# A change to a kernel

A Trainium2 kernel in Tile. Each change is traced through the code before it is run; then its result is given, and at the end why.

## The inputs

From the reference program:

~~~python
D_MODEL = 1024
BATCH = 1
SEQ = 512
DEPTH = 1
SSD_D_INNER = 1024
SSD_HEAD_DIM = 64
SSD_HEADS = SSD_D_INNER // SSD_HEAD_DIM
SSD_GROUPS = 2
SSD_STATE = 128
SSD_CONV = 4
SSD_CHUNK = 128
SSD_CONV_DIM = SSD_D_INNER + 2 * SSD_GROUPS * SSD_STATE
ATTN_HEAD_DIM = 128
ATTN_HEADS_PER_GROUP = 4
DILATED_GROUPS = ((128, 1), (512, 4), (2048, 16))
ATTN_HEADS = ATTN_HEADS_PER_GROUP * len(DILATED_GROUPS)
ATTN_WIDTH = ATTN_HEADS * ATTN_HEAD_DIM
ATTN_OUT_WIDTH = ATTN_HEADS_PER_GROUP * ATTN_HEAD_DIM
POOL_WINDOWS = (2, 4, 8, 16)
POOL_WIDTH = 1024
POOL_GROUP_WIDTH = POOL_WIDTH // len(POOL_WINDOWS)
N_BRANCHES = 3
D_FF = 4 * D_MODEL
EPS = 1e-6
IN_SIZES = (SSD_D_INNER, SSD_CONV_DIM, SSD_HEADS, ATTN_WIDTH, ATTN_WIDTH, ATTN_WIDTH, POOL_WIDTH, N_BRANCHES * D_MODEL)
IN_WIDTH = SSD_D_INNER + SSD_CONV_DIM + SSD_HEADS + 3 * ATTN_WIDTH + POOL_WIDTH + N_BRANCHES * D_MODEL
kernel_name = "hybrid_ssd_dilattn_pool_gated"
_drawn_inputs = setup_inputs
def setup_inputs(seed: int = 0) -> dict:
    key = jax.random.key(seed)
    ks = jax.random.split(key, 24)
    n = jax.random.normal
    L, D = DEPTH, D_MODEL
    u01 = jax.random.uniform(ks[9], (L, SSD_HEADS))
    dt0 = jnp.exp(u01 * (math.log(0.1) - math.log(0.001)) + math.log(0.001))
    return {
        "x": n(ks[0], (BATCH, SEQ, D), jnp.float32),
        "c": n(ks[1], (BATCH, D), jnp.float32),
        "w_ada": n(ks[2], (L, D, 6 * D)) * D ** -0.5,
        "b_ada": n(ks[3], (L, 6 * D)) * 0.01,
        "norm1_w": 1.0 + 0.05 * n(ks[4], (L, D)),
        "norm2_w": 1.0 + 0.05 * n(ks[5], (L, D)),
        "w_in": n(ks[6], (L, D, IN_WIDTH)) * D ** -0.5,
        "conv_w": n(ks[7], (L, SSD_CONV, SSD_CONV_DIM)) * SSD_CONV ** -0.5,
        "conv_b": n(ks[8], (L, SSD_CONV_DIM)) * 0.01,
        "dt_bias": dt0 + jnp.log(-jnp.expm1(-dt0)),
        "a_log": jnp.log(jax.random.uniform(ks[10], (L, SSD_HEADS), minval=1.0, maxval=16.0)),
        "d_skip": 1.0 + 0.05 * n(ks[11], (L, SSD_HEADS)),
        "ssd_norm_w": 1.0 + 0.05 * n(ks[12], (L, SSD_D_INNER)),
        "w_ssd_out": n(ks[13], (L, SSD_D_INNER, D)) * SSD_D_INNER ** -0.5,
        "q_norm_w": 1.0 + 0.05 * n(ks[14], (L, ATTN_HEAD_DIM)),
        "k_norm_w": 1.0 + 0.05 * n(ks[15], (L, ATTN_HEAD_DIM)),
        "w_attn_out": n(ks[16], (L, ATTN_OUT_WIDTH, D)) * ATTN_OUT_WIDTH ** -0.5,
        "w_pool_mix": n(ks[17], (L, len(POOL_WINDOWS), POOL_GROUP_WIDTH, POOL_GROUP_WIDTH)) * POOL_GROUP_WIDTH ** -0.5,
        "pool_scale": 1.0 + 0.05 * n(ks[18], (L, POOL_WIDTH)),
        "w_pool_out": n(ks[19], (L, POOL_WIDTH, D)) * POOL_WIDTH ** -0.5,
        "w_out": n(ks[20], (L, D, D)) * D ** -0.5,
        "w_ff1": n(ks[21], (L, D, D_FF)) * D ** -0.5,
        "w_ff2": n(ks[22], (L, D_FF, D)) * D_FF ** -0.5,
    }
def setup_inputs(seed=0):
    import zlib
    import numpy as np
    out = dict(_drawn_inputs(seed))
    spreads = {}
    factors = {'b_ada': 3.101,
     'conv_b': 8.0,
     'd_skip': 7.707,
     'ssd_norm_w': 3.972,
     'q_norm_w': 8.0,
     'k_norm_w': 8.0,
     'pool_scale': 3.813}
    for name, (base, spread) in spreads.items():
        noise = np.random.default_rng([zlib.crc32(name.encode()), seed]).standard_normal(out[name].shape)
        drawn = base * np.exp(spread * noise) if base else spread * noise
        out[name] = __import__('jax').numpy.asarray(drawn.astype(out[name].dtype))
    for name, factor in factors.items():
        out[name] = (out[name] * factor).astype(out[name].dtype)
    return out
~~~

## The kernel

This version passes the check below. Parts that the changes do not touch are left out, as marked.

~~~python
import math
from contextlib import ExitStack
import numpy as np
import concourse.bass as bass
import concourse.tile as tile
from concourse import mybir
from concourse._compat import with_exitstack
F32 = mybir.dt.float32
F32R = mybir.dt.float32r
AF = mybir.ActivationFunctionType
ALU = mybir.AluOpType
PSUM = bass.MemoryType.PSUM
AX = mybir.AxisListType.X
P = 128
D = 1024
T = 512
EPS = 1e-6
MASKED = -1.0e30
WINDOWS = (2, 4, 8, 16)
NBLK = 49
WARM = (7, 2, 8, 5, 7)
AHEAD = 300
SOON = 200
def _alibi_slopes(n):
    def pow2(k):
        start = 2.0 ** (-8.0 / k)
        return [start ** (i + 1) for i in range(k)]
    c = 2 ** math.floor(math.log2(n))
    s = pow2(n) if c == n else pow2(c) + pow2(2 * c)[0::2][: n - c]
    return np.sort(np.asarray(s, np.float32))[::-1].copy()
def _layout():
    off, at = {}, 0
    for name, width in (("ident", P), ("tri", P), ("edge", 64), ("mjb", 4), ("mpr", 4),
                        ("al0", 1024), ("al1", 512), ("al2", 512), ("toNat", 512), ("toMod", 512)):
        off[name] = (at, width)
        at += width
    return off, at
COFF, NCONST = _layout()
def _constants():
    m = np.zeros((P, NCONST), np.float32)
    def put(name, a):
        at, width = COFF[name]
        a = np.asarray(a, np.float32).reshape(a.shape[0], -1)
        assert a.shape[1] == width
        m[: a.shape[0], at : at + width] = a
# ... lines 46 to 48 left out
    edge = np.ones((4, 16), np.float32)
    for gi, w in enumerate(WINDOWS):
        t = np.arange(w)
        edge[gi, :w] = w / (t + 1.0)
    put("edge", np.tile(edge.reshape(1, -1), (P, 1)))
# ... lines 54 to 72 left out
NVCOLS = _at
Z, XS, BCC, Q, K, VV, U, GS, GA, GP = 0, 2, 4, 5, 8, 11, 14, 16, 18, 20
@with_exitstack
def kernel_body(ctx: ExitStack, tc: tile.TileContext, a: dict, out: bass.AP, dbg=None):
    nc = tc.nc
    cpool = ctx.enter_context(tc.tile_pool(name="cpool", bufs=1))
    sm = ctx.enter_context(tc.tile_pool(name="sm", bufs=1))
    raws = ctx.enter_context(tc.tile_pool(name="raws", bufs=4))
    wsp = ctx.enter_context(tc.tile_pool(name="wsp", bufs=3))
    exp = ctx.enter_context(tc.tile_pool(name="exp", bufs=1))
    gp = ctx.enter_context(tc.tile_pool(name="gp", bufs=1))
    dp = ctx.enter_context(tc.tile_pool(name="dp", bufs=1, space=bass.MemoryType.DRAM))
    pp = ctx.enter_context(tc.tile_pool(name="pp", bufs=1, space=PSUM))
    cnt = [0]
    def uid(s):
        cnt[0] += 1
        return f"{s}_{cnt[0]}"
    class Slots:
        def __init__(self, pool, prefix, n):
            self.pool, self.prefix = pool, prefix
            self.idle, self.used = list(range(n)), {}
        def take(self, name, dt):
            i = self.idle.pop(0)
            t = self.pool.tile([P, T], dt, tag=f"{self.prefix}{i}", name=uid(name), bufs=1)
            self.used[id(t)] = (i, t)
            return t
        def free(self, t):
            self.idle.append(self.used.pop(id(t))[0])
    sb, banks = Slots(gp, "b", NBLK), Slots(pp, "p", 8)
    def blk(name, dt=F32):
        return sb.take(name, dt)
    def free(*ts):
        for t in ts:
            for slots in (sb, banks):
                if id(t) in slots.used:
                    slots.free(t)
    def doubles(name, tags=("L0", "L1", "N0", "N1")):
        ts = [exp.tile([P, 2, T], F32R, tag=tag, name=uid(name)) for tag in tags]
        return [t[:, i, :] for t in ts for i in range(2)]
    def small(shape, name, bufs=1, dt=F32):
        return sm.tile(shape, dt, tag=name, name=uid(name), bufs=bufs)
    def psm(name="m"):
        return banks.take("ps" + name, F32)
    def acc():
        return psm("acc")
    def show(name, ap):
        if dbg is not None:
            dbg(name, ap)
    mm = nc.tensor.matmul
    V, S = nc.vector, nc.scalar
    ncut = COFF["al0"][0]
    cst = cpool.tile([P, ncut + 48], F32, name="cst")
    def C(name):
        at, width = COFF[name]
        return cst[:, at : at + width]
    def table(name):
        at, width = COFF[name]
        t = [blk(name) for _ in range(width // T)]
        for i, x in enumerate(t):
            nc.gpsimd.dma_start(x, a["const"][:, at + i * T : at + (i + 1) * T])
        return t
# ... lines 134 to 141 left out
    def vc(name, i=0, n=1):
        return vec[:, VCOLS[name][0] + i : VCOLS[name][0] + i + n]
    cw = vc("conv_w", 0, 48).rearrange("p (j n) -> p j n", j=4)
    def rsqrt_small(ss, n, name):
        var, rt, y, t = (small([P, ss.shape[1]], name + x, 2) for x in "vryt")
        S.activation(rt, ss, AF.Sqrt, scale=1.0 / n, bias=epsc)
        V.tensor_scalar(var, ss, 1.0 / n, EPS, ALU.mult, ALU.add)
        V.reciprocal(y, rt)
        V.tensor_tensor(t, y, y, ALU.mult)
        V.scalar_tensor_tensor(t, t, -0.5, var, ALU.mult, ALU.mult)
        V.scalar_tensor_tensor(y, t, 1.5, y, ALU.add, ALU.mult)
        return y
    def token_rsqrt(sums, n, name):
        nb = sums.shape[1] // P
        sp = psm(name)
        for b in range(nb):
            mm(sp[:, b : b + 1], lhsT=sums[:, b * P : (b + 1) * P], rhs=ones[:, 0:1], start=True, stop=True)
        ss = small([P, 4], name, 2)[:, :nb]
        V.tensor_copy(ss, sp[:, :nb])
        free(sp)
        return rsqrt_small(ss, n, name + str(nb))
    def spread(r, nb, name):
        rp = psm(name)
        for b in range(nb):
            dg = small([P, P], "diag", 2)
            V.tensor_scalar(dg, ident, r[:, b : b + 1], None, ALU.mult)
            mm(rp[:, b * P : (b + 1) * P], lhsT=ones, rhs=dg, start=True, stop=True)
        return rp
    def add_square(sums, x):
        if sums is None:
            sums = blk("sums")
            S.activation(sums, x, AF.Square)
        else:
            sq = blk("sq")
            S.activation(sq, x, AF.Square)
            V.tensor_tensor(sums, sums, sq, ALU.add)
            free(sq)
        return sums
    modv = small([P, 4, 8], "modv")
    rows, loaded = [(part, k) for part in (2, 3, 4, 5) for k in range(8)], []
    def ada_piece():
        if len(loaded) == 2 or not rows:
            part, k, wa = loaded.pop(0)
            d = small([P, 2], "dot", 4)
            for i in range(2):
                V.scalar_tensor_tensor(wa[i], wa[i], 1.0, crow[i], ALU.mult, ALU.mult, accum_out=d[:, i : i + 1])
            free(*wa)
            V.scalar_tensor_tensor(modv[:, part - 2, k : k + 1], d[:, 0:1], d[:, 1:2], vc("b_ada", part * 8 + k), ALU.add, ALU.add)
        if rows:
            part, k = rows.pop(0)
            wa = [blk("wa") for _ in range(2)]
            for i in range(2):
# ... lines 194 to 197 left out
    def tick():
        fs = side[:1] + background[: st.get("pace", 0)]
        del side[:1], background[: st.get("pace", 0)]
        if not fs:
            return
        with tc.issue_after(edges[0].ins), tc.issue_after(edges[1].ins):
            for f in fs:
                f()
    def flush():
        while side:
            side.pop(0)()
    def wsplit_add(raw, src):
        wh = wsp.tile([P, 2, T], F32R, tag="wh", name=uid("wh"))
        wl = wsp.tile([P, 2, T], F32R, tag="wl", name=uid("wl"))
        S.copy(wh, raw)
        edges[0] = S.mul(wl, wh.bitcast(F32), -1.0)
        nc.gpsimd.dma_start(wl, src, accum_op=ALU.add)
        return wh, wl
    def wsplit(raw, shape):
        wh = wsp.tile(shape, F32R, tag="wh", name=uid("wh"))
        wl = wsp.tile(shape, F32R, tag="wl", name=uid("wl"))
        edges[:] = S.copy(wh, raw), V.tensor_tensor(wl, raw, wh.bitcast(F32), ALU.subtract)
        return wh, wl
    def wstream(w, nk, ch, k0=0, ahead=None):
        for kp in range(nk // 2):
            with tc.high_priority(offset=AHEAD if ahead is None else ahead):
                raw = raws.tile([P, 2, T], F32, tag="raw", name=uid("raw"))
                nc.sync.dma_start(raw, w[ch, k0 // 2 + kp])
                if st.get("adds"):
                    wh, wl = wsplit_add(raw, w[ch, k0 // 2 + kp])
                else:
                    wh, wl = wsplit(raw, [P, 2, T])
            for i in range(2):
                yield 2 * kp + i, wh[:, i, :], wl[:, i, :]
            tick()
    def mm3(ps, wh, wl, xh, xl, first, last):
        mm(ps, lhsT=wh, rhs=xl, start=first, stop=False)
        mm(ps, lhsT=wh, rhs=xh, start=False, stop=False)
        mm(ps, lhsT=wl, rhs=xh, start=False, stop=last)
    def gemm_feat(w, nk, ch, ah, al, k0=0):
        ps = [acc() for _ in range(4)]
        for k, wh, wl in wstream(w, nk, ch, k0):
            for j in range(4):
                cs = slice(j * P, (j + 1) * P)
                mm3(ps[j], wh[:, cs], wl[:, cs], ah[k], al[k], k == 0, k == nk - 1)
        return ps
    def toks(t, mod):
        return t.rearrange("p (j r) -> p r j" if mod else "p (r j) -> p r j", r=4)
    def gemm_tok(w, nk, ch, ah, al, ahead=None):
        ps = [acc() for _ in range(4)]
        for k, wh, wl in wstream(w, nk, ch, 0, ahead):
            th, tl = toks(ah[k], False), toks(al[k], False)
            for j in range(4):
                mm3(ps[j], th[:, j, :], tl[:, j, :], wh, wl, k == 0, k == nk - 1)
        return ps
    def split(x, name):
        h, l = blk(name + "h", F32R), blk(name + "l", F32R)
        S.copy(h, x)
        V.tensor_tensor(l, x, h.bitcast(F32), ALU.subtract)
        return h, l
    def evac(ps, name, func=AF.Copy):
        with tc.high_priority(offset=SOON):
            xs = [blk(name) for _ in ps]
            for x, p in zip(xs, ps):
                if func is AF.Copy:
                    S.copy(x, p)
                else:
                    S.activation(x, p, func)
        free(*ps)
        return xs
    w_in = a["w_in"]
    E = mybir.EngineType
    with tc.manual_schedule(engines={E.DVE, E.Activation, E.PE, E.SP}):
# ... lines 271 to 274 left out
        def w_load(k):
            for ch in (Q, K):
                wt[ch, k] = blk("wst")
                nc.sync.dma_start(wt[ch, k], w_in[ch, k // 2][:, k % 2, :])
        homes = {"r": (raws, "raw"), "h": (wsp, "wh"), "l": (wsp, "wl")}
        def ada_whole(part, k):
            pool, tag = homes["rrrhlhlrrrhlhlhl"[2 * k + 1 - part]]
            w = pool.tile([P, 2, T], F32, tag=tag, name=uid("wada"))
            src = a["w_ada"][part * 8 + k].rearrange("p (i t) -> p i t", i=2)
            if k:
                nc.sync.dma_start(w, src)
            else:
                for i in range(2):
                    nc.sync.dma_start(w[:, i, :], src[:, i, :])
            return w
# ... lines 290 to 303 left out
        def dot_half(k, i, half, d):
            x = wa[i][:, half, :]
            V.scalar_tensor_tensor(x, x, vc("norm1_w", k) if i == 0 else 1.0, crow[half], ALU.mult, ALU.mult, accum_out=d)
        def dot(k, i, d):
            V.scalar_tensor_tensor(wa[i], wa[i], vc("norm1_w", k) if i == 0 else 1.0, crow2, ALU.mult, ALU.mult, accum_out=d)
        wparts = {}
        def w_high(ch, k):
            wparts[ch, k] = blk("wsh", F32R), blk("wsl", F32R)
            S.copy(wparts[ch, k][0], wt[ch, k])
        def w_low(ch, k):
            wh, wl = wparts[ch, k]
            V.tensor_tensor(wl, wt[ch, k], wh.bitcast(F32), ALU.subtract)
            free(wt[ch, k])
        wps = psm("warm")
        def warm(n):
            for _ in range(n):
                mm(wps[:, :P], lhsT=ones, rhs=ones, start=True, stop=True)
        sp = psm("sx")
        def square_sums(s, first=False, last=False):
            for b in range(4):
                mm(sp[:, b : b + 1], lhsT=s[:, b * P : (b + 1) * P], rhs=ones[:, 0:1], start=first and b == 0, stop=last and b == 3, skip_group_check=True)
        sq = []
        def square(k):
            sq.append(blk("sq"))
            S.activation(sq[k], xT[k], AF.Square)
        def add(i, j):
            V.tensor_tensor(sq[j], sq[i], sq[j], ALU.add)
            free(sq[i])
# ... lines 332 to 365 left out
        warm(WARM[3])
        rp = psm("rx")
        dg = [small([P, P], f"diag{b}") for b in range(4)]
        for b in range(4):
            if b == 0:
                V.tensor_scalar(dg[b], ident, r[:, b : b + 1], None, ALU.mult)
            else:
                S.mul(dg[b], ident, r[:, b : b + 1])
            mm(rp[:, b * P : (b + 1) * P], lhsT=ones, rhs=dg[b], start=True, stop=True)
        warm(WARM[4])
        w_high(Q, 0)
# ... lines 377 to 380 left out
        hh = [cpool.tile([P, T], F32R, name=f"hh{k}", tag=f"hh{k}") for k in range(8)]
        hl = [cpool.tile([P, T], F32R, name=f"hl{k}", tag=f"hl{k}") for k in range(8)]
        rh = doubles("rh")
        rl = [blk(f"rl{k}", F32R) for k in range(8)]
        us = {}
        def by_residue(part, k):
            return S.copy(toks((rh, rl)[part][k], False), toks((hh, hl)[part][k], True).bitcast(F32))
        def normed(k, R, ts=slice(0, T)):
            if k not in us:
                us[k] = blk("u1")
            V.tensor_tensor(us[k][:, ts], xT[k][:, ts], R[:, ts], ALU.mult)
        def modulate(k, o, ts=slice(0, T)):
            S.activation(o[:, ts], us[k][:, ts], AF.Identity, bias=A1[k][:, 1:2], scale=A1[k][:, 0:1])
        def low(k):
            u = us.pop(k)
            i = V.tensor_tensor(hl[k], u, hh[k].bitcast(F32), ALU.subtract)
            free(u, xT[k])
            return i
        ha, hb = slice(0, T // 2), slice(T // 2, T)
        normed(0, rp, ha)
        for i in range(2):
            V.scalar_tensor_tensor(A1[0][:, i : i + 1], d0[:, i : i + 1], pre[:, 0, i : i + 1], d1[:, i : i + 1], ALU.add, ALU.add)
        modulate(0, hh[0], ha)
        normed(0, rp, hb)
        modulate(0, hh[0], hb)
        S.copy(R1, rp)
        free(rp, wps)
        qkw = small([P, 1], "qkw")
        qps = [acc() for _ in range(4)]
        kps = [acc() for _ in range(4)]
        for k in range(8):
            modulate(k, us[k])
            w_low(Q, k)
            w_low(K, k)
# ... lines 415 to 433 left out
            def products(ch, ps, t, w, first=False, last=False):
                for j in range(4):
                    mm(ps[j], lhsT=t[:, j, :], rhs=w, start=first, stop=last)
# ... lines 437 to 449 left out
    def take(ps, name):
        xs, ss = evac(ps, name), small([P, 16], "ss" + name, 2)
        for tb in range(4):
            sq = blk("sq")
            S.activation(sq, xs[tb], AF.Square)
            V.tensor_reduce(ss[:, tb * 4 : tb * 4 + 4], sq.rearrange("p (h e) -> p h e", h=4), AX, ALU.add)
            free(sq)
        return xs, rsqrt_small(ss, P, "r" + name)
    def take_k(ps):
        ks, rk = take(ps, "k")
        for tb in range(4):
            kv = ks[tb].rearrange("p (h e) -> p h e", h=4)
            with tc.high_priority(offset=SOON):
                V.tensor_tensor(kv, kv, rk[:, tb * 4 : tb * 4 + 4].unsqueeze(2).broadcast_to([P, 4, P]), ALU.mult)
        return ks
    def take_v(ps):
        return evac(ps, "v")
    def prob_ap(pt, gi, b):
        if gi == 0:
            n = P if b == 0 else 2 * P
            return pt[b // 2][:, (b % 2 + 1) * 2 * P - n : (b % 2 + 1) * 2 * P]
        return pt[0][:, b * P : (b + 1) * P]
    def scores(gi, qs, rq, ks):
        mx, zs = small([P, 16], f"mx{gi}"), small([P, 16], f"zs{gi}")
        nmx = small([P, 16], "nmx", 2)
        nkey = 2 * P if gi == 0 else P
        pr, turned, tab = [], {}, []
        def turn(h):
# ... lines 478 to 481 left out
            tp = psm("qT")
            for tb in range(4):
                nc.tensor.transpose(tp[:, tb * P : (tb + 1) * P], qs[tb][:, hs], ident)
            S.copy(qT, tp)
            free(tp)
            tp = psm("kT")
            for tb in range(4):
                nc.tensor.transpose(tp[:, tb * P : (tb + 1) * P], ks[tb][:, hs], ident)
            S.activation(kT, tp, AF.Copy, scale=qkw)
            free(tp)
            if h == 3:
                free(*qs, *ks)
            turned[h] = qT, kT
        def score(h):
            qT, kT = turned.pop(h)
            mxh = mx[:, h * 4 : h * 4 + 4]
            al = tab[h * nkey // T][:, h * nkey % T : h * nkey % T + nkey]
# ... lines 499 to 523 left out
        def piece(h):
            def go():
                if h < 4:
                    turn(h)
                if h > 0:
                    score(h - 1)
            return go
# ... lines 531 to 533 left out
    def exchange(src, mask, sel, name):
        ps = psm(name)
        sv = src.rearrange("p s (h i) -> p (s h) i", i=4)
        mk = C(mask).unsqueeze(1).broadcast_to([P, 8, 4])
        for i in range(4):
            t = small([P, 8, 4], "exch", 4)
            V.tensor_tensor(t, sv[:, :, i : i + 1].broadcast_to([P, 8, 4]), mk, ALU.mult)
            mm(ps[:, :32], lhsT=sel[:, i * P : (i + 1) * P], rhs=t.rearrange("p x j -> p (x j)"), start=(i == 0), stop=(i == 3))
        r = small([P, 2, 16], name)
        V.tensor_copy(r.rearrange("p s x -> p (s x)"), ps[:, :32])
        free(ps, sel)
        return r
    def weight(mine, other, name):
        M, e, f, t = (small([P, 16], name + x) for x in "Mefz")
        V.tensor_tensor(M, mine[:, 0, :], other[:, 0, :], ALU.max)
        V.tensor_tensor(e, mine[:, 0, :], M, ALU.subtract)
        V.tensor_tensor(f, other[:, 0, :], M, ALU.subtract)
        S.activation(e, e, AF.Exp)
        S.activation(f, f, AF.Exp)
# ... lines 553 to 558 left out
    def joint(stats):
# ... lines 560 to 562 left out
        V.tensor_tensor(m12[:, 0, :], m1, m2, ALU.max)
        V.tensor_tensor(d1, m1, m12[:, 0, :], ALU.subtract)
        V.tensor_tensor(d2, m2, m12[:, 0, :], ALU.subtract)
        S.activation(d1, d1, AF.Exp)
        S.activation(d2, d2, AF.Exp)
# ... lines 568 to 579 left out
    def attn_turn(h, probs, fs):
        res = []
        for gi in range(3):
# ... lines 583 to 586 left out
            pT = [blk("pT") for _ in pt]
            for half in range(len(pt)):
                tp = psm("pT")
                lo = P if (gi == 0 and half == 0) else 0
# ... lines 591 to 596 left out
    def attn_out(h, pTs, vals):
# ... lines 598 to 615 left out
        with tc.high_priority(offset=SOON):
            st["edges"] = S.copy(oh[h], op), V.tensor_tensor(ol[h], op, oh[h].bitcast(F32), ALU.subtract)
        free(op)
    halves = ta, tb = slice(0, T // 2), slice(T // 2, T)
    def input_sums(xh, xl):
        tq, tmp = [], []
        def piece(k):
            def go():
# ... lines 624 to 627 left out
                V.tensor_tensor(t2, xh[k + 4].bitcast(F32), xl[k + 4].bitcast(F32), ALU.add)
                V.tensor_tensor(x[:, ta], t1[:, tb], t1[:, ta], ALU.subtract)
                V.tensor_tensor(x[:, tb], t2[:, tb], x[:, ta], ALU.subtract)
                V.tensor_tensor(y[:, ta], t2[:, tb], t1[:, tb], ALU.subtract)
                V.tensor_tensor(y[:, tb], t2[:, ta], x[:, tb], ALU.subtract)
                tq.append((split(x, "tx"), split(y, "ty")))
                if k == 3:
# ... lines 635 to 637 left out
    def seven_products(w, ch, xh, xl, tq, last=False, sums_late=False):
        L, N, H = [], [], []
        in_b = lambda row, ts: lambda k: (xh[4 * row + k][:, ts], xl[4 * row + k][:, ts])
        in_t = lambda n: lambda k: tuple(t[:, halves[n % 2]] for t in tq[k][n // 2])
        quarters = lambda t: t.rearrange("p i (n c) -> p (i n) c", n=2)
        lo, hi = ta, tb
        with tc.high_priority(offset=AHEAD):
            for m in range(2):
                L.append(exp.tile([P, 2, T], F32, tag=f"L{m}", name=uid("rawl")))
                H.append(raws.tile([P, 2, T], F32, tag="raw", name=uid("raw")))
                nc.sync.dma_start(L[m], w[ch, m])
                nc.sync.dma_start(H[m], w[ch, 2 + m])
            def parts(srcs):
                wh = wsp.tile([P, 2, T], F32R, tag="wh", name=uid("wh"))
                wl = wsp.tile([P, 2, T], F32R, tag="wl", name=uid("wl"))
                outs = [(wh, wl)] if len(srcs) == 1 else [(quarters(wh)[:, 2 * m : 2 * m + 2, :], quarters(wl)[:, 2 * m : 2 * m + 2, :]) for m in range(2)]
                for x, (h, l) in zip(srcs, outs):
                    S.copy(h, x)
                    V.tensor_tensor(l, x, h.bitcast(F32), ALU.subtract)
                return wh, wl
            a00 = parts([L[m][:, :, lo] for m in range(2)])
            for m in range(2):
                n = exp.tile([P, 2, T], F32, tag=f"N{m}", name=uid("wsum"))
                V.tensor_tensor(n[:, :, lo], L[m][:, :, hi], H[m][:, :, hi], ALU.add)
                V.tensor_tensor(L[m][:, :, hi], L[m][:, :, lo], L[m][:, :, hi], ALU.subtract)
                V.tensor_tensor(n[:, :, hi], n[:, :, lo], L[m][:, :, lo], ALU.subtract)
                V.tensor_tensor(L[m][:, :, lo], H[m][:, :, lo], n[:, :, hi], ALU.subtract)
                N.append(n)
        def pair(p, cols):
            return [tuple(t[:, i, cols] for t in p) for i in range(2)]
        def quarter(p):
            return [tuple(quarters(t)[:, i, :] for t in p) for i in range(4)]
        def product(ps, k0, ws, b, first=False):
            for k, (wh, wl) in enumerate(ws, k0):
                bh, bl = b(k)
                for j in range(2):
                    o, cs = ps[:, j * 256 : j * 256 + 256], slice(j * P, (j + 1) * P)
                    for n, (x, y) in enumerate(((wh, bl), (wh, bh), (wl, bh))):
                        mm(o, lhsT=x[:, cs], rhs=y, start=first and k == 0 and j == 0 and n == 0, stop=k == 3 and n == 2, skip_group_check=True)
        def keep(ps):
            with tc.high_priority(offset=SOON):
                t = blk("keep")
                S.copy(t, ps)
            return t
        def add(j0, ts, x, y):
            with tc.high_priority(offset=SOON):
                for j in range(2):
                    c = slice(j * 256, j * 256 + 256)
                    V.tensor_tensor(rs[j0 + j][:, ts], x[:, c], y[:, c], ALU.add)
            free(x, y)
        X, Z = acc(), acc()
        product(X, 0, quarter(a00), in_b(0, ta), first=True)
        p1 = keep(X)
        def first_quarter():
            rs.extend(blk("r") for _ in range(4))
            with tc.high_priority(offset=AHEAD):
                a01 = parts([H[m][:, :, lo] for m in range(2)])
            Y = acc()
            product(Y, 0, quarter(a01), in_b(1, ta), first=True)
            add(0, ta, Y, p1)
        rs = []
        if sums_late:
# ... lines 700 to 714 left out
        for m in range(2):
# ... lines 716 to 718 left out
            if m == 1:
                u3 = keep(X)
            product(Z, 2 * m, pair(s43, lo), in_b(1, tb))
            tick()
        add(0, tb, Z, u2)
        add(2, tb, u3, p5)
        with tc.high_priority(offset=AHEAD):
            a11 = parts([H[m][:, :, hi] for m in range(2)])
        product(X, 0, quarter(a11), in_t(3))
        with tc.high_priority(offset=SOON):
            for j in range(2):
                S.copy(rs[2 + j][:, ta], X[:, j * 256 : j * 256 + 256])
        free(X)
        if last:
# ... lines 733 to 736 left out
    def gate(c, ch, tq=None, last=False):
        if tq is None:
            return evac(gemm_feat(w_in, 8, c + ch, hh, hl), "sg", AF.Sigmoid)
        rs = seven_products(w_in, c + ch, hh, hl, tq, last, c == GS)
        for r in rs:
            S.activation(r, r, AF.Sigmoid)
        return rs
# ... lines 744 to 764 left out
    def ssd_steps():
# ... lines 766 to 772 left out
        with tc.high_priority(offset=SOON):
            S.copy(wd[:, :, :16], wdt)
            V.tensor_tensor(wd[:, :, 16:], wdt, wd[:, :, :16].bitcast(F32), ALU.subtract)
        yield
        dps = psm("dt")
# ... lines 778 to 820 left out
        S.activation(dec, cps[:, 64:128], AF.Exp, scale=-1.0)
        V.tensor_tensor(dst, pc, cps[:, 64:128], ALU.subtract)
        free(cps)
        S.activation(dst, dst, AF.Exp)
# ... lines 825 to 828 left out
        pt, prow = blk("pcT"), dp.tile([16, T], F32, name="prow")
# ... lines 830 to 833 left out
    def conv_silu(x, n):
        t = blk("conv")
        S.activation(t, x, AF.Identity, bias=vc("conv_b", n), scale=cw[:, 3, n : n + 1])
        for i in range(1, 4):
            V.scalar_tensor_tensor(t[:, i:], x[:, : T - i], cw[:, 3 - i, n : n + 1], t[:, i:], ALU.mult, ALU.add)
        free(x)
        S.activation(t, t, AF.Silu)
        return t
    hp = lambda t: t.rearrange("p (h e) -> p h e", h=8)
    def ssd_states(g, xs, BC):
        BT, CT = BC[g], BC[2 + g]
# ... lines 845 to 887 left out
    def ssd_heads(g, j, xs, z):
# ... lines 889 to 896 left out
        for half in range(2):
            hd, M, fs = g * 8 + 2 * j + half, Ms[half], slice(64 * half, 64 * half + 64)
            S.activation(e[fs, P:], M[fs, P:], AF.Exp, scale=-1.0)
            for c in range(4):
# ... lines 901 to 904 left out
                else:
                    V.tensor_scalar(M[:, cs], M[:, cs], pc[:, hc], 0.0, ALU.subtract, ALU.max)
            S.activation(M, M, AF.Exp, scale=-1.0)
            V.tensor_tensor(M, M, cb, ALU.mult)
# ... lines 909 to 932 left out
    def ssd_scale(g):
        st["rr", g] = token_rsqrt(st["sums", g], T, "rr")
    def ssd_norm(g, ys):
        rr = spread(st["rr", g], 4, "rr")
        with tc.high_priority(offset=SOON):
            for j in range(4):
                V.scalar_tensor_tensor(ys[j], ys[j], vc("ssd_norm_w", 4 * g + j), rr, ALU.mult, ALU.mult)
        free(rr, st["sums", g])
        for y in ys:
            h, l = split(y, "yn")
            free(y)
            yh.append(h)
            yl.append(l)
    def pool(half):
        us = evac(gemm_feat(w_in, 8, U + half, hh, hl), "u")
        for j in range(4):
            gi = 2 * half + j // 2
            u = us[j]
            cur, d = u, 1
            while d < WINDOWS[gi]:
# ... lines 953 to 958 left out
            V.tensor_tensor(cur[:, : d - 1], cur[:, : d - 1], C("edge")[:, gi * 16 : gi * 16 + d - 1], ALU.mult)
            V.scalar_tensor_tensor(cur, cur, 1.0 / d, u, ALU.mult, ALU.subtract)
            free(u)
            x, y = split(cur, "pd")
            free(cur)
            dh.append(x)
            dl.append(y)
    mixw, stage = [], []
    def mix_weights(n):
        raw = raws.tile([P, 2, T], F32, tag="raw", name=uid("wmix"))
        for i in range(2):
            nc.sync.dma_start(raw[:, i, :].rearrange("p (k c) -> p k c", k=2), a["w_pool_mix"][2 * n + i])
        wh, wl = (exp.tile([P, 2, T], F32R, tag=f"{x}{n}", name=uid("wm" + x)) for x in "LN")
        S.copy(wh, raw)
        V.tensor_tensor(wl, raw, wh.bitcast(F32), ALU.subtract)
        mixw.extend([t[:, i, :].rearrange("p (k c) -> p k c", k=2) for t in (wh, wl)] for i in range(2))
    def pool_mix(gi):
        wh, wl = mixw[gi]
        if gi == 0:
            stage.extend(blk("pool", F32R) for _ in range(8))
        for m in range(2):
            ps = psm("mix")
            cs = slice(m * P, (m + 1) * P)
            for k in range(2):
                mm3(ps, wh[:, k, cs], wl[:, k, cs], dh[2 * gi + k], dl[2 * gi + k], k == 0, k == 1)
            x, y = stage[4 * (gi % 2) + 2 * m : 4 * (gi % 2) + 2 * m + 2]
            S.activation(x, ps, AF.Copy, scale=vc("pool_scale", gi * 2 + m))
            V.scalar_tensor_tensor(y, ps, vc("pool_scale", gi * 2 + m), x.bitcast(F32), ALU.mult, ALU.subtract)
            free(ps)
            for t, l in ((x, ph_), (y, pl_)):
                l.append(dp.tile([P, T], F32, name=uid("pool")))
                nc.gpsimd.dma_start(l[-1], t.bitcast(F32))
        if gi == 3:
            free(*stage)
        free(*dh[2 * gi : 2 * gi + 2], *dl[2 * gi : 2 * gi + 2])
    yh, yl, dh, dl, ph_, pl_ = [], [], [], [], [], []
    def next_of(gen):
        def step():
            next(gen, None)
        return step
    def do(gen, n):
        side.extend([next_of(gen)] * n)
    def call(f, *args):
        side.append(lambda: f(*args))
    probs, vals, stats, pTs, oh, ol = [], [], [], [], [], []
    def turn_head(h):
        pTs.append(attn_turn(h, probs, st["fs"]))
    def out_head(h):
        attn_out(h, pTs[h], vals)
        if h == 3:
            for v in vals:
                free(*v)
    def do_joint():
        st["fs"] = joint(stats)
    def take_x(g):
        ps = evac(gemm_feat(w_in, 8, XS + g, hh, hl), "xc")
        return [conv_silu(ps[j], 4 * g + j) for j in range(4)]
    def take_z(g):
        return evac(gemm_feat(w_in, 8, Z + g, hh, hl), "z", AF.Silu)
    def rest(n):
        side.extend([lambda: None] * n)
    def do_heads(g, xs, z):
        gens = [ssd_heads(g, j, xs, z) for j in range(4)]
        side.append(lambda: next(gens[0]))
        for j in range(-1, 4):
            def go(j=j):
                for i in (j + 2, j + 1, j):
                    if 0 <= i < 4:
                        next(gens[i], None)
            side.append(go)
        rest(1)
        call(ssd_scale, g)
        call(ssd_norm, g, xs)
    with tc.issue_after(edgeV.ins), tc.issue_after(edgeS.ins):
        qs, rq = take(qps, "q")
        ks = take_k(kps)
        do(ssd_steps(), 5)
        scores(0, qs, rq, ks)
        qps = gemm_tok(w_in, 8, Q + 1, rh, rl, 0)
    for gi in (1, 2):
        if gi > 1:
            qps = gemm_tok(w_in, 8, Q + gi, rh, rl)
        qs, rq = take(qps, "q")
        kps = gemm_tok(w_in, 8, K + gi, rh, rl)
        ks = take_k(kps)
        flush()
        rest(gi - 1)
        scores(gi, qs, rq, ks)
    st["pace"] = 1
    vals.append(take_v(gemm_tok(w_in, 8, VV, hh, hl)))
    call(do_joint)
    vals.append(take_v(gemm_tok(w_in, 8, VV + 1, rh, rl)))
    for h in range(4):
        call(turn_head, h)
    vals.append(take_v(gemm_tok(w_in, 8, VV + 2, rh, rl)))
    free(*rl)
    for h in range(4):
        call(out_head, h)
    ps = evac(gemm_feat(w_in, 8, BCC, hh, hl), "xc")
    with tc.issue_after(st["edges"][0].ins), tc.issue_after(st["edges"][1].ins):
        BC = [conv_silu(ps[i], 8 + i) for i in range(4)]
    xs0 = take_x(0)
    rest(1)
    do(ssd_states(0, xs0, BC), 6)
    z0 = take_z(0)
    do_heads(0, xs0, z0)
    xs1 = take_x(1)
    z1 = take_z(1)
    do(ssd_states(1, xs1, BC), 6)
    sg = gate(GA, 0)
    do_heads(1, xs1, z1)
    project(a["w_attn_out"], 4, 0, oh, ol, sg, first=True)
    sg = gate(GA, 1)
    project(a["w_attn_out"], 4, 1, oh, ol, sg, first=True)
    show("oT", [h.bitcast(F32) for h in oh + ol])
    tq, sums = input_sums(hh, hl)
    pool(0)
    call(mix_weights, 0)
    st["adds"] = True
    pool(1)
    call(pool_mix, 0)
    side.append(lambda: (mix_weights(1), pool_mix(1)))
    call(pool_mix, 2)
    call(pool_mix, 3)
    side.extend(sums)
    sg = gate(GS, 0)
    project(a["w_ssd_out"], 8, 0, yh, yl, sg)
    flush()
    st["adds"] = False
    sg = gate(GS, 1, tq)
    project(a["w_ssd_out"], 8, 1, yh, yl, sg)
    def again(l, name):
        for i, d in enumerate(l):
            l[i] = blk(name, F32R)
            nc.gpsimd.dma_start(l[i], d)
    again(ph_, "poolh")
    again(pl_, "pooll")
    for ch in range(2):
        sg = gate(GP, ch, tq, ch == 1)
        project(a["w_pool_out"], 8, ch, ph_, pl_, sg, last=True)
    flush()
    assert not background
    show("mixed", [h.bitcast(F32) for h in mh + ml])
    A2 = small([P, 8], "A2")
    V.scalar_tensor_tensor(A2, modv[:, 2, :], 1.0, vc("norm2_w", 0, 8), ALU.add, ALU.mult)
    xT = [blk(f"xr{k}") for k in range(8)]
    for k in range(8):
        nc.sync.dma_start(xT[k], a["x"][k])
    def resident(w, ch, n, homes=()):
        res, homes = [], list(homes)
        for kp in range(n // 2):
            with tc.high_priority(offset=AHEAD):
                raw = raws.tile([P, 2, T], F32, tag="raw", name=uid("raw"))
                nc.sync.dma_start(raw, w[ch, kp])
                if n // 2 - kp <= len(homes) // 2:
                    wh, wl = (exp.tile([P, 2, T], F32R, tag=homes.pop(0), name=uid("wrx")) for _ in range(2))
                    S.copy(wh, raw)
                    V.tensor_tensor(wl, raw, wh.bitcast(F32), ALU.subtract)
                    res.extend((wh[:, i, :], wl[:, i, :]) for i in range(2))
                else:
                    for i in range(2):
                        res.append(split(raw[:, i, :], "wr"))
        return res
    ops = gemm_feat(a["w_out"], 8, 0, mh, ml)
    sums = None
    for d in range(4):
        V.scalar_tensor_tensor(xT[d], ops[d], modv[:, 0, d : d + 1], xT[d], ALU.mult, ALU.add)
        sums = add_square(sums, xT[d])
    free(*ops)
    wres, wres1 = resident(a["w_out"], 1, 8), resident(a["w_ff1"], 0, 8, ("L0", "L1", "N0", "N1"))
    gh = [cpool.tile([P, T], F32R, name=f"gh{k}", tag=f"hh{k}") for k in range(8)]
    gl = [cpool.tile([P, T], F32R, name=f"gl{k}", tag=f"hl{k}") for k in range(8)]
    hw = T // 2
    E = mybir.EngineType
    with tc.manual_schedule(engines={E.DVE, E.Activation, E.PE}):
        junk2 = small([P, 1], "junk1")
        S.activation(junk2, sums[:, 0:1], AF.Sqrt)
        tmp = crow
        turn_of = [0]
        def half_tile():
            i = turn_of[0] = (turn_of[0] + 1) % 4
            return tmp[i // 2][:, i % 2 * hw : (i % 2 + 1) * hw]
        def out_block(ts, j):
            ps, cs = acc(), slice(j * P, (j + 1) * P)
            for k in range(8):
                wh, wl = wres[k]
                mm3(ps[:, : ts.stop - ts.start], wh[:, cs], wl[:, cs], mh[k][:, ts], ml[k][:, ts], k == 0, k == 7)
            return ps
        def residual(ts, j, ps):
            d = 4 + j
            V.scalar_tensor_tensor(xT[d][:, ts], ps[:, : ts.stop - ts.start], modv[:, 0, d : d + 1], xT[d][:, ts], ALU.mult, ALU.add)
            free(ps)
            sq = tmp[0] if ts.stop - ts.start == T else half_tile()
            S.activation(sq, xT[d][:, ts], AF.Square)
            if j < 3:
                V.tensor_tensor(sums[:, ts], sums[:, ts], sq, ALU.add)
            return sq
        def sum_tokens(ts, sq):
            sp = psm("r2")
            for b in range(2):
                mm(sp[:, b : b + 1], lhsT=sums[:, ts][:, b * P : (b + 1) * P], rhs=ones[:, 0:1], start=True, stop=False)
                mm(sp[:, b : b + 1], lhsT=sq[:, b * P : (b + 1) * P], rhs=ones[:, 0:1], start=False, stop=True)
            return sp
        us = {}
        def high2(ts, rp, k):
            u = us[k] = half_tile()
            V.scalar_tensor_tensor(u, xT[k][:, ts], A2[:, k : k + 1], rp[:, :hw], ALU.mult, ALU.mult)
            S.activation(gh[k][:, ts], u, AF.Identity, bias=modv[:, 1, k : k + 1])
        def low2(ts, k):
            V.scalar_tensor_tensor(gl[k][:, ts], us.pop(k), modv[:, 1, k : k + 1], gh[k][:, ts].bitcast(F32), ALU.add, ALU.subtract)
        def norm2(ts, rp, ks):
            for n, k in enumerate(ks):
                high2(ts, rp, k)
                if n > 0:
                    low2(ts, ks[n - 1])
            low2(ts, ks[-1])
        def ff_rows(ts, ks):
            for k in ks:
                wh, wl = wres1[k]
                for j in range(4):
                    o, cs = ff[j][:, ts], slice(j * P, (j + 1) * P)
                    for n, (x, y) in enumerate(((wh, gl), (wh, gh), (wl, gh))):
                        mm(o, lhsT=x[:, cs], rhs=y[k][:, ts], start=k == 0 and n == 0 and ts.start == 0, stop=k == 7 and n == 2, skip_group_check=True)
        def scale(sp):
            r = rsqrt_small(sp[:, :2], D, "r22")
            free(sp)
            return r
        both = slice(0, T)
        residual(both, 0, out_block(both, 0))
        for j in range(1, 4):
            sq = residual(ta, j, out_block(ta, j))
        ps = out_block(tb, 1)
        r = scale(sum_tokens(ta, sq))
        residual(tb, 1, ps)
        ps = out_block(tb, 2)
        rp = spread(r, 2, "r2")
        norm2(ta, rp, (0, 1))
        residual(tb, 2, ps)
        norm2(ta, rp, (2,))
        sq = residual(tb, 3, out_block(tb, 3))
        ff = [acc() for _ in range(4)]
        ff_rows(ta, (0,))
        sp = sum_tokens(tb, sq)
        norm2(ta, rp, (3,))
        r = scale(sp)
        norm2(ta, rp, (4,))
        ff_rows(ta, (1, 2))
        rpb = spread(r, 2, "r2")
        norm2(tb, rpb, range(5))
        ff_rows(ta, (3, 4))
        ff_rows(tb, range(5))
        for k in range(5, 8):
            norm2(ta, rp, (k,))
            norm2(tb, rpb, (k,))
        free(rp, rpb)
        ff_rows(both, range(5, 8))
    free(sums, *mh, *ml)
    for w in wres + wres1[:4]:
        free(*w)
    show("x1", xT)
    show("h2", [h.bitcast(F32) for h in gh + gl])
    full = slice(0, T)
    acts = {}
    def parts_of(c, rs):
        acts[c] = []
        for r in rs:
            acts[c].append(split(r, "a"))
            free(r)
    def square_relu(c, ps):
        rs = []
        for j in range(4):
            r = blk("relu")
            for p, ts in ps[j]:
                S.activation(r[:, ts], p[:, : ts.stop - ts.start], AF.Relu)
                free(p)
            V.tensor_tensor(r, r, r, ALU.mult)
            rs.append(r)
        parts_of(c, rs)
    def first_chunk(c):
        rs = seven_products(a["w_ff1"], c, gh, gl, tq, c == 7)
        for r in rs:
            V.scalar_tensor_tensor(r, r, 0.0, r, ALU.max, ALU.mult)
        parts_of(c, rs)
    def residual2(ch, j, ts, p, out_now):
        d = 4 * ch + j
        with tc.high_priority(offset=SOON):
            V.scalar_tensor_tensor(xT[d][:, ts], p[:, : ts.stop - ts.start], modv[:, 3, d : d + 1], xT[d][:, ts], ALU.mult, ALU.add)
        free(p)
        if out_now:
            (nc.scalar if j % 2 == 0 or ts.start else nc.sync).dma_start(out[d][:, ts], xT[d][:, ts])
    def second(c):
        xh, xl = zip(*acts[c])
        for ch in range(2):
            if c < 7 or ch == 0:
                for j, p in enumerate(gemm_feat(a["w_ff2"], 4, ch, xh, xl, k0=4 * c)):
                    residual2(ch, j, full, p, c == 7)
            else:
                ws = [(wh, wl) for _, wh, wl in wstream(a["w_ff2"], 4, ch, 4 * c)]
                for j, ts in ((0, full), (1, full), (2, full), (3, ta), (3, tb)):
                    p, cs = acc(), slice(j * P, (j + 1) * P)
                    for k, (wh, wl) in enumerate(ws):
                        mm3(p[:, : ts.stop - ts.start], wh[:, cs], wl[:, cs], xh[k][:, ts], xl[k][:, ts], k == 0, k == 3)
                    residual2(ch, j, ts, p, True)
        for t in acts.pop(c):
            free(*t)
    square_relu(0, [[(ff[j], full)] for j in range(4)])
    square_relu(1, [[(p, full)] for p in gemm_feat(a["w_ff1"], 8, 1, gh, gl)])
    tq, pieces = input_sums(gh, gl)
    for f in pieces:
        f()
    second(0)
    for c in range(2, 8):
        first_chunk(c)
        second(c - 1)
    second(7)
_INS = ["x", "c", "w_ada", "b_ada", "norm1_w", "norm2_w", "w_in", "conv_w", "conv_b", "dt_bias", "a_log", "d_skip",
        "ssd_norm_w", "w_ssd_out", "q_norm_w", "k_norm_w", "w_attn_out", "w_pool_mix", "pool_scale", "w_pool_out",
        "w_out", "w_ff1", "w_ff2"]
def _laid_out(inputs):
    f = {name: np.asarray(inputs[name]) for name in _INS}
    def tiles(w):
        k, n = w.shape
        return w.reshape(k // 256, 2, P, n // T, T).transpose(3, 0, 2, 1, 4)
    w_in = f["w_in"][0]
    g = {
        "x": f["x"][0].T.reshape(8, P, T),
        "c": f["c"],
        "w_ada": f["w_ada"][0].T.reshape(48, P, D),
        "vec": np.concatenate([f[name].reshape(-1, P) for name in VCOLS]).T,
        "hvec": np.concatenate([f[name].reshape(1, 16) for name in ("dt_bias", "a_log", "d_skip")], 1),
        "w_in": tiles(np.concatenate([w_in[:, :2560], w_in[:, 2576:]], 1)),
        "w_dt": w_in[:, 2560:2576].reshape(8, P, 16).transpose(1, 0, 2),
        "w_pool_mix": f["w_pool_mix"][0].reshape(4, 2, P, 256).transpose(0, 2, 1, 3),
    }
    for name in ("w_ssd_out", "w_attn_out", "w_pool_out", "w_out", "w_ff1", "w_ff2"):
        g[name] = tiles(f[name][0])
    g["const"] = _constants()
    return {name: np.ascontiguousarray(v) for name, v in g.items()}
def kernel(**inputs):
    import concourse.bacc as _bacc
    from concourse.bass_utils import run_bass_kernel_spmd as _run
    nc = _bacc.Bacc("TRN2", target_bir_lowering=False, num_devices=1)
    arrays, args = {}, {}
    for name, v in _laid_out(inputs).items():
        arrays[f"in_{name}_dram"] = v
        args[name] = nc.dram_tensor(f"in_{name}_dram", v.shape, mybir.dt.from_np(v.dtype), kind="ExternalInput").ap()
    o = nc.dram_tensor("out_0_dram", (8, P, T), F32, kind="ExternalOutput").ap()
    with tile.TileContext(nc) as tc:
        kernel_body(tc, args, o)
    r = _run(nc, [arrays], core_ids=[0])
    return np.ascontiguousarray(r.results[0]["out_0_dram"].reshape(D, T).T).reshape(1, T, D)
~~~

## The check

Each version is built for the chip and then run in the instruction-level simulator with its race detector on. The run must end, and the outputs must be finite and agree with the reference within bounds. A version can fail by a data race, a semaphore race, a deadlock, NaN or inf, wrong values, a read of memory that it has not written, or a refusal by the build. The simulator fills memory that was never written with NaN and refuses most reads of bytes that still belong to an earlier tile. Tile gives a tile its slot at its first write; tiles of one tag take their slots in the order in which the code first writes them, while other ready work may be reordered; a deadlock over slots is found when the kernel is built.

## Change 1, to the kernel above

~~~diff
--- before.py
+++ after.py
@@ -1161,17 +1161,18 @@
             return sp
         us = {}
         def high2(ts, rp, k):
-            u = us[k] = half_tile()
+            u = us[ts.start, k] = half_tile()
             V.scalar_tensor_tensor(u, xT[k][:, ts], A2[:, k : k + 1], rp[:, :hw], ALU.mult, ALU.mult)
             S.activation(gh[k][:, ts], u, AF.Identity, bias=modv[:, 1, k : k + 1])
         def low2(ts, k):
-            V.scalar_tensor_tensor(gl[k][:, ts], us.pop(k), modv[:, 1, k : k + 1], gh[k][:, ts].bitcast(F32), ALU.add, ALU.subtract)
+            V.scalar_tensor_tensor(gl[k][:, ts], us.pop((ts.start, k)), modv[:, 1, k : k + 1], gh[k][:, ts].bitcast(F32), ALU.add, ALU.subtract)
+        late = []
         def norm2(ts, rp, ks):
-            for n, k in enumerate(ks):
+            for k in ks:
                 high2(ts, rp, k)
-                if n > 0:
-                    low2(ts, ks[n - 1])
-            low2(ts, ks[-1])
+                late.append((ts, k))
+                if len(late) > 1:
+                    low2(*late.pop(0))
         def ff_rows(ts, ks):
             for k in ks:
                 wh, wl = wres1[k]
@@ -1200,16 +1201,20 @@
         ff_rows(ta, (0,))
         sp = sum_tokens(tb, sq)
         norm2(ta, rp, (3,))
+        low2(*late.pop())
         r = scale(sp)
-        norm2(ta, rp, (4,))
         ff_rows(ta, (1, 2))
         rpb = spread(r, 2, "r2")
+        norm2(ta, rp, (4,))
         norm2(tb, rpb, range(5))
         ff_rows(ta, (3, 4))
+        norm2(ta, rp, (5,))
         ff_rows(tb, range(5))
-        for k in range(5, 8):
+        norm2(tb, rpb, (5,))
+        for k in range(6, 8):
             norm2(ta, rp, (k,))
             norm2(tb, rpb, (k,))
+        low2(*late.pop())
         free(rp, rpb)
         ff_rows(both, range(5, 8))
     free(sums, *mh, *ml)
~~~

### Trace

1. The diff by hunk.
 - `high2`: the dict key becomes `(ts.start, k)`. It touches `us` and the four half tiles of `tmp`.
 - `low2`: pops that same key. It touches `gl`.
 - `norm2`: its own trailing `low2` goes; a list `late` carries one pending pair across calls.
 - After `norm2(ta, rp, (3,))`: an explicit `low2(*late.pop())`.
 - `norm2(ta, rp, (4,))` moves behind `ff_rows(ta, (1, 2))` and `spread(r, 2, "r2")`.
 - `norm2(ta, rp, (5,))` and `norm2(tb, rpb, (5,))` leave the loop and stand around `ff_rows(tb, range(5))`; the loop becomes 6 and 7.
 - A last `low2(*late.pop())` stands before `free(rp, rpb)`.
 No tag, shape or bank count is added.

2. Keys. `ta = slice(0, T // 2)` and `tb = slice(T // 2, T)`, so `ts.start` is 0 or 256. At k = 5 the ta and tb entries may be alive together, and a key of `k` alone would have let one replace the other. The new key separates them. `norm2` appends `(ts, k)` and `low2(*late.pop(0))` unpacks to `(ts, k)`, matching the signature. Key handling closes.

3. Does a pending `u` survive in its half tile? `half_tile` does `(turn_of[0] + 1) % 4`, and it is also called by `residual` for half-width work. The run by hand, with half numbers:
 - `residual(both, 0, ...)` uses `tmp[0]` and does not rotate.
 - `residual(ta, 1..3)`: halves 1, 2, 3; `sq` in 3 is read by `sum_tokens(ta, sq)`.
 - `residual(tb, 1)`: half 0, consumed by its own add.
 - `norm2(ta, rp, (0, 1))`: k=0 in 1, k=1 in 2, then `low2(ta, 0)`. Pending: ta1 in 2.
 - `residual(tb, 2)`: half 3, consumed by its add. Half 2 is untouched.
 - `norm2(ta, rp, (2,))`: half 0, then `low2(ta, 1)` reads 2. Pending: ta2 in 0.
 - `residual(tb, 3)`: half 1, held as `sq`. Half 0 is untouched.
 - `sum_tokens(tb, sq)` reads 1.
 - `norm2(ta, rp, (3,))`: half 2, `low2(ta, 2)` reads 0; the explicit pop runs `low2(ta, 3)` on 2. `late` is empty.

4. The rest of the rotation.
 - `norm2(ta, rp, (4,))`: half 3, one entry, no `low2`.
 - `norm2(tb, rpb, range(5))`: tb0 in 0 then low ta4 from 3; tb1 in 1 then low tb0; tb2 in 2 then low tb1; tb3 in 3 then low tb2; tb4 in 0 then low tb3. Pending: tb4 in 0.
 - `norm2(ta, rp, (5,))`: half 1, low tb4 from 0. Pending: ta5 in 1.
 - `norm2(tb, rpb, (5,))`: half 2, low ta5 from 1.
 - k=6: ta6 in 3, low tb5 from 2; tb6 in 0, low ta6 from 3.
 - k=7: ta7 in 1, low tb6 from 0; tb7 in 2, low ta7 from 1.
 - The last pop runs `low2(tb, 7)` on 2.
 A pending value is followed by at most two allocations before its read is written in the code, and four would be needed to reuse its half. No overwrite.

5. Does any `ff_rows` read a `gl` half before the code writes it? A deferred `low2` makes that the sharpest question, since `gl` is a fresh tile under `hl` tags.
 - `ff_rows(ta, (0,))`: gl0 ta was written in the first `norm2`.
 - `ff_rows(ta, (1, 2))`: gl1 came with k=2, gl2 with k=3; both precede.
 - `ff_rows(ta, (3, 4))`: gl3 by the explicit pop, gl4 inside the tb range when tb0 was appended.
 - `ff_rows(tb, range(5))`: gl0 to gl3 tb inside the range, gl4 tb by the `low2` that `norm2(ta, rp, (5,))` triggers just before.
 - `ff_rows(both, range(5, 8))`: ta5, tb5, ta6, tb6, ta7 by the chain, and tb7 by the final pop.
 Each `gh` half is written in `high2`, no later than its `gl`. Had the explicit pop been missing, ta3 would still have been written by the next append; at the end, tb7 depends on the final pop, which is there.

6. Could the moved spread stall or run out of banks? `psm` takes and frees keep their order, since `norm2` takes none. At `rpb` the holders are four `ff`, `rp`, and `rpb`: six of eight, with `sp` freed in `scale`. `spread(r, 2, "r2")` takes `r` from `scale(sp)`, which now precedes it directly, apart from `ff_rows(ta, (1, 2))`. `rpb` is written before `norm2(tb, rpb, ...)`. `rp` is last read by `high2(ta, rp, 7)`, before `free(rp, rpb)`; the closing `low2` reads no PSUM. Banks close.

7. Engine order under `manual_schedule`. VectorE's `low2` waits for ScalarE's `gh`; ScalarE's activation waits for VectorE's `u`, which stands earlier. Every dependency points backward in code order, including the `diag` tiles with two buffers that PE reads after VectorE writes. No instruction waits on a later one, so no cycle.

8. Reuse of a half across engines: `u` is written by VectorE and read by ScalarE and VectorE; squares are written by ScalarE and read by PE or VectorE. These are ordinary tile accesses, and Tile generates semaphores for read-after-write and write-after-read, including on one engine. The pipeline-drain warning of the Trainium skill's VectorE page, that a same-engine read needs a wait, is met by those semaphores.

9. PSUM accumulation. In `ff_rows`, `start` is true only for k=0, n=0, ta; that call still comes first on each bank. The Trainium skill's PSUM page says the first matmul clears bits for the whole bank and quadrants, so tb at k=0 finds clear bits and overwrites. The moves leave the order of the `ff_rows` calls as it was: ta 0, ta 1–2, ta 3–4, tb 0–4, both 5–7. `stop` has no bearing. The sums are unchanged.

10. Operand legality. `low2` and `high2` issue the same instruction forms on the same shapes, 128 by 256, with one PSUM tensor input in `high2` and none in `low2`. Nothing new arises. The omitted bodies listed in the brief do not touch this section's `late` or `us`, as far as the printed lines show.

11. Weighing. No fault was found. The riskiest new access is the `ff_rows` read of gl4's tb half after a deferred write; `norm2(ta, rp, (5,))` ahead of it pops and writes that half, and the final `low2(*late.pop())` does the same for tb7. The forecast is a pass.

Verdict before the run: it passes the check (chance of passing: 95 in 100).

### Result

The version passed the check.

## Why change 1 passed

A near version read memory that it had not written, or went out of bounds:

~~~text
RuntimeError: Attempt to read data for sbuf tensor gl4_6755 (id: 1127) accessed memory that's potentially conflicting with
  - hl4_258 (line 382, id: 75)
~~~

From that version to this one:

~~~diff
--- before.py
+++ after.py
@@ -1209,6 +1209,8 @@
         norm2(tb, rpb, range(5))
         ff_rows(ta, (3, 4))
+        norm2(ta, rp, (5,))
         ff_rows(tb, range(5))
-        for k in range(5, 8):
+        norm2(tb, rpb, (5,))
+        for k in range(6, 8):
             norm2(ta, rp, (k,))
             norm2(tb, rpb, (k,))
~~~

The easiest break is a deferred `low2`. `norm2` keeps one pair in `late`, so `norm2(tb, rpb, range(5))` ends with (tb, 4) pending: `gh[4]` has its tb half, `gl[4]` does not. The next read of that half is `ff_rows(tb, range(5))`, through the pair `(wh, gl)`. In between, `norm2(ta, rp, (5,))` appends a second entry, so `if len(late) > 1` pops (tb, 4) and writes it.

The near version lacked that call. Its `for k in range(5, 8)` began only after `ff_rows(tb, range(5))`, so the matmul at k = 4 read `gl4` too early. The message agrees: it names a read of `gl4_6755` conflicting with `hl4_258`, and `gl` is made under `tag=f"hl{k}"`, the slot of the earlier tile. It does not name the half; tb follows from the code. The rule is the checker's refusal of bytes still belonging to an earlier tile, as the message shows; the order of pop and read comes from the code.

The final `low2(*late.pop())` does the same work for `gl[7]` before `ff_rows(both, range(5, 8))`. Removing it is not run.

The trace in hindsight. The forecast was right. Step 5 decided it: it placed the write of the tb half of gl4 in the `low2` triggered by `norm2(ta, rp, (5,))`, just ahead of `ff_rows(tb, range(5))`, the very spot where the near version failed. Recounting steps 3 and 4 gives the same halves, with at most two allocations between a pending value and its read; six of eight banks in step 6 also holds. Step 10 mentions omitted bodies, but `late` and this `us` dict are made and used only in the printed block, so nothing rests on them. The pass agrees with steps 6 to 9 on banks, order and accumulation in the simulator; it settles nothing about the chip.

To carry over. When a change defers the last write of a software pipeline across calls, list the entry still pending at each call's end and check that it is flushed before the next reader of that tile half, which may be an intermediate consumer and not only the final one.
